# A change to a kernel

A Trainium2 kernel in Tile. Each change is traced through the code before it is run; then its result is given, and at the end why.

## The inputs

From the reference program:

~~~python
D_MODEL = 1024
BATCH = 1
SEQ = 256
DEPTH = 2
HEAD_DIM = 64
A_HEADS = 6
B_HEADS = 5
C_HEADS = 5
MIX_WIDTH = (A_HEADS + B_HEADS + C_HEADS) * HEAD_DIM
DILATED_PATTERNS = ((128, 1), (512, 4), (2048, 16))
MLA_Q_RANK = 256
MLA_KV_RANK = 128
MLA_NOPE_DIM = 64
MLA_ROPE_DIM = 32
MLA_V_DIM = HEAD_DIM
IDX_HEADS = 8
IDX_DIM = 64
IDX_ROPE_DIM = 32
TOPK_MAX = 256
D_FF = 2816
MACARON_WEIGHT = 0.5
N_BUCKETS = 32
MAX_DISTANCE = 128
ROPE_THETA = 10000.0
QBLOCK = 128
RMS_EPS = 1e-6
N_MOD = 9
NEG_INF = -1e30
IN_SPLITS = (A_HEADS * HEAD_DIM, A_HEADS * HEAD_DIM, A_HEADS * HEAD_DIM,
             MLA_Q_RANK, MLA_KV_RANK, MLA_ROPE_DIM,
             C_HEADS * HEAD_DIM, C_HEADS * HEAD_DIM, C_HEADS * HEAD_DIM,
             IDX_HEADS * IDX_DIM, IDX_DIM, IDX_HEADS)
IN_WIDTH = sum(IN_SPLITS)
kernel_name = 'hybrid_dilated_mla_dsa_macaron_adaln'
~~~

The reference program's inputs, by name, type and shape:

~~~text
x: float32 [1, 256, 1024]
c: float32 [1, 1024]
positions: int32 [1, 256]
rel_bias: float32 [32, 11]
ada_w: float32 [2, 1024, 9216]
ada_b: float32 [2, 9216]
norm_ffn1: float32 [2, 1024]
ffn1_w_gu: float32 [2, 1024, 5632]
ffn1_w_down: float32 [2, 2816, 1024]
norm_mix: float32 [2, 1024]
w_in: float32 [2, 1024, 3112]
mla_q_norm: float32 [2, 256]
mla_w_uq: float32 [2, 256, 480]
mla_kv_norm: float32 [2, 128]
mla_w_ukv: float32 [2, 128, 640]
idx_k_norm: float32 [2, 64]
w_out: float32 [2, 1024, 1024]
norm_ffn2: float32 [2, 1024]
ffn2_w_gu: float32 [2, 1024, 5632]
ffn2_w_down: float32 [2, 2816, 1024]
final_norm: float32 [1024]
~~~

## The kernel

This version passes the check below. Parts that the changes do not touch are left out, as marked.

~~~python
from contextlib import ExitStack
import numpy as np
import concourse.bass as bass
import concourse.tile as tile
from concourse import mybir
from concourse._compat import with_exitstack
from concourse.masks import make_identity
F32 = mybir.dt.float32
F32R = mybir.dt.float32r
I32 = mybir.dt.int32
AF = mybir.ActivationFunctionType
ALU = mybir.AluOpType
PSUM = bass.MemoryType.PSUM
DRAM = bass.MemoryType.DRAM
P = 128
DEPTH = 2
D = 1024
KD = D // P
T = 256
NT = T // P
DFF = 2816
NB = DFF // 256
# ... lines 23 to 28 stand in the diff
QA, KA, VA, CQ, CKV, KR, QC, KC, VC, IQ, IK, IW = (
    0, 384, 768, 1152, 1408, 1536, 1568, 1888, 2208, 2528, 3040, 3104)
# ... lines 31 to 36 stand in the diff
            0.0010000000474974513, 0.000562341301701963, 0.0003162277571391314, 0.00017782794020604342]
BUCKET_FIRST = [0, 1, 2, 3, 4, 5, 6, 7, 8, 9, 10, 11, 12, 13, 14, 15,
                16, 19, 21, 24, 27, 31, 35, 40, 46, 52, 59, 67, 77, 87, 99, 113]
def ada_unit(l, v, i):
    return ("kc", "ada_w", l, (2 * i, 2 * i + 2), [(v * D, D)])
def gu_unit(name, l, b, side):
    if b == 0:
        return ("kc", name, l, (4 * side, 4 * side + 4), [(0, 256), (DFF, 256)])
    return ("ck", name, l, (0, KD), [(side * DFF + b * 256, 256)])
def dn_unit(name, l, b):
    return ("kc", name, l, (2 * b, 2 * b + 2), [(0, D)])
def win_unit(l, kind, ks, segs):
# ... lines 49 to 69 stand in the diff
    w = w[ks[0] * P:ks[1] * P]
    w = np.concatenate([w[:, c:c + n] for c, n in segs], axis=1)
    nk = ks[1] - ks[0]
    if kind == "kc":
        return w.reshape(nk, P, -1).transpose(1, 0, 2).reshape(P, -1)
    return w.reshape(nk, P, -1, P).transpose(1, 2, 0, 3).reshape(P, -1)
def g1_units(l):
    segs = [(CQ, 384), (IK, 64), (KR, 32), (IW, 8)]
    return [win_unit(l, "kc", (0, 4), segs), win_unit(l, "kc", (4, 8), segs)]
def g2_units(l):
# ... lines 80 to 88 left out
class Stream:
    def __init__(self):
        self.units = []
    def add(self, u):
# ... lines 93 to 95 left out
@with_exitstack
def trunk(ctx, tc, stream, x, cols, rows, positions, rel_bias, ada_b, final_norm, onehot, addc, inv, out, order):
    nc = tc.nc
    V, S, G, PE, SY = nc.vector, nc.scalar, nc.gpsimd, nc.tensor, nc.sync
    cst = ctx.enter_context(tc.tile_pool(name="cst", bufs=1))
    wk = ctx.enter_context(tc.tile_pool(name="wk", bufs=2))
    ps = ctx.enter_context(tc.tile_pool(name="ps", bufs=4, space=PSUM))
    dr = ctx.enter_context(tc.tile_pool(name="dr", bufs=1, space=DRAM))
    off = [0]
    cnt = [0]
# ... lines 106 to 128 stand in the diff
        return ps.tile([P, 512], F32, tag="A", name=nm("pa"))
    def mm3(o, a, b, asl, bsl, first, last):
        ah, al = a
        bh, bl = b
        PE.matmul(o, ah[asl], bh[bsl], start=first, stop=False)
        PE.matmul(o, ah[asl], bl[bsl], start=False, stop=False)
        PE.matmul(o, al[asl], bh[bsl], start=False, stop=last)
# ... lines 136 to 144 stand in the diff
    invt = cst.tile([P, 16], F32, name="invt")
    SY.dma_start(invt, bass.AP(tensor=inv.tensor, offset=inv.offset, ap=[[0, P], [1, 16]]))
    ident = cst.tile([P, P], F32, name="ident")
# ... lines 148 to 155 stand in the diff
    V.memset(mhalf, -0.5)
    invn = cst.tile([P, 3], F32, name="invn")
    for i, w in enumerate((256, 128, 64)):
        V.memset(invn[:, i:i + 1], 1.0 / w)
    cond = cst.tile([P, KD], F32, name="cond")
    S.activation(cond, colt[:, 0:8], AF.Silu)
    def rsqrt(dst, src):
        G.tensor_tensor(dst, src, mhalf[:, :src.shape[1]], op=ALU.pow)
    cosf = cst.tile([P, NT, 32], F32, name="cosf")
    sinf = cst.tile([P, NT, 32], F32, name="sinf")
    def rope_tables():
        pos = cst.tile([P, NT], F32, name="pos")
        V.tensor_copy(pos, pos_i)
        a = cst.tile([P, NT, 16], F32, name="rt_a")
        k = cst.tile([P, NT, 16], F32, name="rt_k")
        kh = cst.tile([P, NT, 16], F32, name="rt_kh")
        kl = cst.tile([P, NT, 16], F32, name="rt_kl")
        for t in range(NT):
            V.tensor_scalar(a[:, t], invt, pos[:, t:t + 1], None, op0=ALU.mult)
        magic = 1.5 * 2.0 ** 23
        two_pi = 2.0 * np.pi
        def bits(v, n):
            e = np.floor(np.log2(abs(v)))
            q = 2.0 ** (e - n + 1)
            return float(np.round(v / q) * q)
        c1 = bits(two_pi, 11)
        c2 = bits(two_pi - c1, 11)
        c3 = float(np.float32(two_pi - c1 - c2))
        V.tensor_scalar(k, a, 1.0 / two_pi, None, op0=ALU.mult)
        V.tensor_scalar(k, k, magic, None, op0=ALU.add)
        V.tensor_scalar(k, k, -magic, None, op0=ALU.add)
        V.tensor_scalar(kh, k, 1.0 / 4096.0, None, op0=ALU.mult)
        V.tensor_scalar(kh, kh, magic, None, op0=ALU.add)
        V.tensor_scalar(kh, kh, -magic, None, op0=ALU.add)
        V.tensor_scalar(kh, kh, 4096.0, None, op0=ALU.mult)
        V.tensor_sub(kl, k, kh)
        for m, c in ((kh, c1), (kl, c1), (kh, c2), (kl, c2), (k, c3)):
            V.scalar_tensor_tensor(a, m, -c, a, op0=ALU.mult, op1=ALU.add)
        lim = 3.1415925
        V.tensor_scalar(a, a, lim, -lim, op0=ALU.min, op1=ALU.max)
        V.tensor_scalar(k, a, -1.0, None, op0=ALU.mult)
        V.tensor_tensor(kl, a, k, op=ALU.max)
        V.tensor_scalar(kl, kl, -1.0, float(np.pi / 2), op0=ALU.mult, op1=ALU.add)
        S.activation(sinf[:, :, 16:32], a, AF.Sin)
# ... lines 200 to 230 stand in the diff
                PE.matmul(p, flip, s[:, j * 512:(j + 1) * 512], start=True, stop=True)
                V.tensor_copy(biasm[:, 4 * q + 2 * j:4 * q + 2 * j + 2, :], p.rearrange("p (h j) -> p h j", h=2))
    class Ada:
        def __init__(self, l, v):
            self.l, self.v, self.i = l, v, 0
# ... lines 236 to 249 stand in the diff
        def finish(self):
            l, v, acc = self.l, self.v, self.acc
            if v in (G1, G2, G3):
                hi, lo = split(acc)
                g = wk.tile([P, D], F32, tag="gate", name=nm("gate"), bufs=1)
                for j in range(2):
                    p = psB()
                    js = slice(j * 512, (j + 1) * 512)
                    PE.matmul(p, ones_r, hi[:, js], start=True, stop=False)
                    PE.matmul(p, ones_r, lo[:, js], start=False, stop=True)
                    S.activation(g[:, js], p, AF.Copy, scale=(1.0 if v == G2 else 0.5))
                mods[l, v] = g
# ... lines 262 to 275 stand in the diff
        def __init__(self, jobs, parts):
            self.q = [Ada(*j) for j in jobs]
            self.n = 4 * len(jobs)
            self.parts, self.i = parts, 0
        def run(self):
            for _ in range(spread(self.n, self.parts, self.i)):
                self.q[0].step()
                if self.q[0].i == 4:
                    self.q.pop(0)
            self.i += 1
    def rstd_of(t, z):
        ss = wk.tile([P, 4], F32, tag="ss", name=nm("ss"), bufs=4)
        for j in range(2):
            js = slice(j * 512, (j + 1) * 512)
            S.activation(z[:, js], h[t][:, js], AF.Square, scale=1.0 / 32.0, accum_out=ss[:, j:j + 1])
# ... lines 291 to 297 stand in the diff
        for j in range(2):
            js = slice(j * 512, (j + 1) * 512)
            if j == 0:
# ... lines 301 to 315 stand in the diff
                    S.activation(o, pp[j][:, c * P:(c + 1) * P], AF.Identity, bias=sh[:, k:k + 1], scale=a[:, k:k + 1])
            zz = z[:, j * 512:(j + 1) * 512].rearrange("p (c t) -> p c t", c=4)
# ... lines 318 to 345 stand in the diff
    def ffn(l, wgu, wdn, nT, norm_fns, jobs, gate_v, first=False):
        acc = [[None, None], [None, None]]
        skew = 2
        gu_units_, dn_units_, act = {}, {}, {}
        def get_gu(b):
            if b not in gu_units_:
                gg = split_unit(load(gu_unit(wgu, l, b, 0)), 2048)
                uu = split_unit(load(gu_unit(wgu, l, b, 1)), 2048)
                gu_units_[b] = (gg, uu)
            return gu_units_[b]
        def gu_mm(p, f):
            gg, uu = get_gu(f // 2)
            for w, o in ((gg[f % 2], 0), (uu[f % 2], 256)):
                for k in range(KD):
                    mm3(p[:, o:o + T], w, (nT[0][:, k], nT[1][:, k]), (slice(None), slice(k * P, (k + 1) * P)),
                        slice(None), k == 0, k == KD - 1)
        def gu_rows(t):
            p = psB()
            ws = [w for side in get_gu(0) for w in side]
            for k in range(KD):
                a = [n[:, k, t * P:(t + 1) * P] for n in nT]
                cs = slice((k % 2) * 512, (k % 2 + 1) * 512)
                mm3(p, a, ws[k // 2], slice(None), (slice(None), cs), k == 0, k == KD - 1)
            sil = wk.tile([P, T], F32, tag="sil", name=nm("sil"))
            S.activation(sil, p[:, 0:256], AF.Silu)
            pr = wk.tile([P, T], F32, tag="pr", name=nm("pr"))
            V.tensor_tensor(pr, sil, p[:, 256:512], op=ALU.mult)
            return pr
        def gu_act(p, f):
            sil = wk.tile([P, T], F32, tag="sil", name=nm("sil"))
            S.activation(sil, p[:, 0:256], AF.Silu)
            pr = wk.tile([P, T], F32, tag="pr", name=nm("pr"))
            V.tensor_tensor(pr, sil, p[:, 256:512], op=ALU.mult)
            ch = chunk_tile()
# ... lines 380 to 388 stand in the diff
        for f in range(2):
            p = psB()
            for t in range(NT):
                PE.transpose(p[:, t * P:(t + 1) * P], pr[t][:, f * P:(f + 1) * P], ident)
            act[f] = chunk_tile()
            S.copy(act[f][0], p[:, 0:T])
            V.tensor_sub(act[f][1], p[:, 0:T], act[f][0].bitcast(F32))
        for b in range(NB):
            get_gu(b)
            for f in (2 * b, 2 * b + 1):
# ... lines 399 to 420 stand in the diff
        t1 = ta[:, 0:32 * g].rearrange("p (g d) -> p g d", g=g)
        t2 = tb[:, 0:32 * g].rearrange("p (g d) -> p g d", g=g)
        V.tensor_tensor(t1, xv, cosf[:, t, None, :].to_broadcast([P, g, 32]), op=ALU.mult)
        V.tensor_tensor(t2[:, :, 0:16], xv[:, :, 16:32], sinf[:, t, None, 0:16].to_broadcast([P, g, 16]), op=ALU.mult)
        V.tensor_tensor(t2[:, :, 16:32], xv[:, :, 0:16], sinf[:, t, None, 16:32].to_broadcast([P, g, 16]), op=ALU.mult)
        V.tensor_add(xv, t1, t2)
    def mixer(l, nT, norm_fns, jobs):
        sl = slice(None)
        gains = wk.tile([P, 448], F32, tag="gains", name=nm("gains"), bufs=1)
        SY.dma_start(gains, bass.AP(tensor=rows.tensor, offset=rows.offset + l * 448, ap=[[0, P], [1, 448]]))
        def tok_proj(p, t, ws, w0, width):
            k = 0
            nk = sum(n for _, n in ws)
            for w, n in ws:
                for i in range(n):
                    a = (nT[0][:, k, t * P:(t + 1) * P], nT[1][:, k, t * P:(t + 1) * P])
                    wv = w0(i)
                    PE.matmul(p, a[0], w[0][:, wv], start=(k == 0), stop=False)
                    PE.matmul(p, a[0], w[1][:, wv], start=False, stop=False)
                    PE.matmul(p, a[1], w[0][:, wv], start=False, stop=(k == nk - 1))
                    k += 1
        def kc_split(units):
            ws = []
            for u in units:
                n = unit_len(u)
                nk = u[3][1] - u[3][0]
                for w in split_unit(load(u), n):
                    ws.append((w, nk // 2))
            return ws, n // nk
        def tok_full(t, units_ws, width):
            p = psA()
            tok_proj(p[:, 0:width], t, units_ws, lambda i: slice(i * width, (i + 1) * width), width)
# ... lines 453 to 458 left out
        for t in range(NT):
            p = tok_full(t, w1, wd1)
            st = wk.tile([P, 12], F32, tag="st", name=nm("st"), bufs=2)
            cc = wk.tile([P, 488], F32, tag="cc", name=nm("cc"), bufs=2)
            for i, (a, b) in enumerate(((0, 256), (256, 384), (384, 448))):
                S.activation(cc[:, a:b], p[:, a:b], AF.Square, accum_out=st[:, i:i + 1])
            V.tensor_tensor(st[:, 3:6], st[:, 0:3], invn, op=ALU.mult)
            V.tensor_scalar(st[:, 6:9], st[:, 3:6], EPS, None, op0=ALU.add)
            rsqrt(st[:, 9:12], st[:, 6:9])
            for i, (a, b) in enumerate(((0, 256), (256, 384), (384, 448))):
                V.scalar_tensor_tensor(cc[:, a:b], p[:, a:b], st[:, 9 + i:10 + i], gains[:, a:b],
                                       op0=ALU.mult, op1=ALU.mult)
            S.copy(cc[:, 448:480], p[:, 448:480])
# ... lines 472 to 478 stand in the diff
        tok = []
        for t in range(NT):
            tk = wk.tile([P, D], F32, tag="tok", name=nm("iqq"))
            p = tok_full(t, w2, wd2)
# ... lines 483 to 491 stand in the diff
            for i in range(3):
                PE.transpose(p[:, i * P:(i + 1) * P], cqk[t][:, i * P:(i + 1) * P], ident)
# ... lines 494 to 500 stand in the diff
                PE.transpose(p[:, i * P:(i + 1) * P], tok[t][:, i * P:(i + 1) * P], ident)
            S.copy(iqT[:, :, t * P:(t + 1) * P], p.rearrange("p (c t) -> p c t", c=4))
        work = wk.tile([P, 384], F32, tag="work", name=nm("work"), bufs=1)
        msk = wk.tile([P, 384], F32R, tag="msk", name=nm("msk"), bufs=1)
        causal = biasm[:, nbias - 1, :]
        for hh in range(IDXH):
            hs = slice((hh % 2) * 64, (hh % 2) * 64 + 64)
# ... lines 508 to 514 stand in the diff
                V.scalar_tensor_tensor(work[:, a:b], rel[:, a:b], cqk[t][:, 480 + hh:481 + hh],
                                       other if hh == 0 else work[:, a:b], op0=ALU.mult, op1=ALU.add)
        m8 = wk.tile([P, 2, 8], F32, tag="m8", name=nm("m8"), bufs=1)
        for r in range(TOPK // 8):
            for t, (a, b) in enumerate(((0, 128), (128, 384))):
# ... lines 520 to 540 stand in the diff
        def wchunk(p, w, c0):
            for k in range(KD):
# ... lines 543 to 549 stand in the diff
            cw += split_unit(load(u), 2048)
        qkC = qk_tiles()
        for i in range(5):
            p = psA()
            wchunk(p, cw[i], 0)
            if i < 2:
                S.activation(qkC[i], p[:, 0:256], AF.Copy, scale=0.125)
                continue
            for half in range(2):
                src = p[half * 64:half * 64 + 64, 0:256]
                s = 2 * i + half
                if s < CH:
                    S.activation(qkC[s // 2][(s % 2) * 64:(s % 2) * 64 + 64, :], src, AF.Copy, scale=0.125)
                else:
# ... lines 564 to 570 stand in the diff
            tok_proj(p[:, 128:320], t, cv, lambda i: slice(i * 192, (i + 1) * 192), 192)
            S.copy(vC[:, t, 0:320], p[:, 0:320])
        otok = []
        def head(qT, kT, v, hv, bias, use_mask, hout):
            p = psB()
            PE.matmul(p[:, 0:128], qT[:, 0:128], kT[:, 0:128], start=True, stop=not use_mask)
            if use_mask:
                PE.matmul(p[:, 0:128], identr, msk[:, 0:128], start=False, stop=True)
            PE.matmul(p[:, 128:384], qT[:, 128:256], kT[:, 0:256], start=True, stop=not use_mask)
            if use_mask:
                PE.matmul(p[:, 128:384], identr, msk[:, 128:384], start=False, stop=True)
            neg = wk.tile([P, 384], F32, tag="neg", name=nm("neg"), bufs=2)
            sm = wk.tile([P, 6], F32, tag="sm", name=nm("sm"), bufs=4)
            for t, (a, b) in enumerate(((0, 128), (128, 384))):
                V.tensor_tensor_reduce(out=neg[:, a:b], in0=p[:, a:b], in1=bias[:, 128:256] if t == 0 else bias,
                                       op0=ALU.add, op1=ALU.min, scale=-1.0, scalar=3.0e38, accum_out=sm[:, t:t + 1])
            pe = wk.tile([P, 384], F32, tag="pe", name=nm("pe"), bufs=2)
            for t, (a, b) in enumerate(((0, 128), (128, 384))):
                S.activation(pe[:, a:b], neg[:, a:b], AF.Exp, bias=sm[:, t:t + 1], scale=-1.0,
                             accum_out=sm[:, 2 + t:3 + t])
            V.reciprocal(sm[:, 4:6], sm[:, 2:4])
            pt = psB()
            for i in range(3):
                PE.transpose(pt[:, i * P:(i + 1) * P], pe[:, i * P:(i + 1) * P], ident)
            pT = wk.tile([P, 384], F32, tag="pT", name=nm("pT"), bufs=2)
# ... lines 596 to 599 left out
            hv = slice(hv * HD, (hv + 1) * HD)
            PE.matmul(p[:, 384:448], pT[:, 0:128], v[:, 0, hv], start=True, stop=True)
            PE.matmul(p[:, 448:512], pT[:, 128:256], v[:, 0, hv], start=True, stop=False)
            PE.matmul(p[:, 448:512], pT[:, 256:384], v[:, 1, hv], start=False, stop=True)
            if not otok:
                for t in range(NT):
                    otok.append(wk.tile([P, D], F32, tag="tok", name=nm("otok")))
            for t in range(NT):
                V.tensor_scalar(otok[t][:, hout * HD:(hout + 1) * HD], p[:, 384 + t * HD:448 + t * HD],
                                sm[:, 4 + t:5 + t], None, op0=ALU.mult)
        qkB = []
        for hh in range(BH):
            p = psB()
# ... lines 613 to 625 stand in the diff
            S.activation(qkA[j], p[:, 0:256], AF.Copy, scale=0.125)
            V.tensor_copy(qkA[3 + j], p[:, 256:512])
        def headB(i):
            head(qkB[i][:, 0:256], qkB[i][:, 256:512], vB, i, causal, False, AH + i)
        def headC(i):
            hs = slice((i % 2) * 64, (i % 2) * 64 + 64)
            head(qkC[i // 2][hs, :], qkC[3 + i // 2][hs, :], vC, i, biasm[:, AH + i, :], True, AH + BH + i)
        def headA(i):
            hs = slice((i % 2) * 64, (i % 2) * 64 + 64)
            head(qkA[i // 2][hs, :], qkA[3 + i // 2][hs, :], vA, i, biasm[:, i, :], False, i)
        a_chunk(0)
        headB(0)
        headB(1)
        a_chunk(1)
        headB(2)
        headB(3)
# ... lines 642 to 650 stand in the diff
        for i in range(1, CH):
            headC(i)
        acc = [[psA() for _ in range(2)] for _ in range(NT)]
        seq = [c for pr in WO_ORDER for c in pr]
        oT, wo = {}, {}
        def prep(ci):
# ... lines 657 to 663 stand in the diff
            chn = chunk_tile()
# ... lines 665 to 697 stand in the diff
        r = rstd_of(t, z)
        for j in range(2):
            js = slice(j * 512, (j + 1) * 512)
            V.scalar_tensor_tensor(z[:, js], h[t][:, js], r, fn[:, js], op0=ALU.mult, op1=ALU.mult)
            SY.dma_start(out[t * P:(t + 1) * P, js], z[:, js])
def shape_tables():
    i = np.arange(512)
    d = 255 - i
    bucket = np.searchsorted(np.asarray(BUCKET_FIRST), np.maximum(d, 0), side="right") - 1
    onehot = ((bucket[None, :] == np.arange(32)[:, None]) & (d >= 0)[None, :]).astype(np.float32)
    cnt = (d >= 0) * ((d <= 128).astype(int) + (d % 4 == 0) + (d % 16 == 0))
    la = np.where(cnt > 0, np.log(np.maximum(cnt, 1)), NEG).astype(np.float32)
    lc = np.where(d >= 0, 0.0, NEG).astype(np.float32)
    return onehot, np.stack([la] * AH + [lc] * (CH + 1))
def build(order, arrays, out_shape):
    import concourse.bacc as bacc
    nc = bacc.Bacc("TRN2", target_bir_lowering=False, num_devices=1)
# ... lines 715 to 721 stand in the diff
_STREAM_LEN = DEPTH * (D * 9 * D + 2 * (D * 2 * DFF + DFF * D) + D * IN_W + D * D + 256 * 480 + 128 * 640)
def kernel(**inputs):
    from concourse.bass_utils import run_bass_kernel_spmd
    inp = {n: np.asarray(a) for n, a in inputs.items()}
# ... lines 726 to 732 stand in the diff
        "positions": inp["positions"].reshape(NT, P).T, "rel_bias": inp["rel_bias"], "ada_b": inp["ada_b"],
        "final_norm": inp["final_norm"], "onehot": onehot, "addc": addc,
        "inv": np.asarray(ROPE_INV, np.float32),
    }
    specs = {n: (a.shape, a.dtype) for n, a in arrays.items()}
    specs["stream"] = ((_STREAM_LEN,), np.float32)
    order = []
    nc = build(order, specs, (T, D))
    stream = np.empty(_STREAM_LEN, np.float32)
    o = 0
    for u in order:
        d = unit_data(u, inp)
# ... lines 745 to 748 left out
    feeds = {f"in_{n}_dram": np.ascontiguousarray(a) for n, a in arrays.items()}
    r = run_bass_kernel_spmd(nc, [feeds], core_ids=[0])
    return r.results[0]["out_0_dram"].reshape(1, T, D)
~~~

## The check

Each version is built for the chip and then run in the instruction-level simulator with its race detector on. The run must end, and the outputs must be finite and agree with the reference within bounds. A version can fail by a data race, a semaphore race, a deadlock, NaN or inf, wrong values, a read of memory that it has not written, or a refusal by the build. The simulator fills memory that was never written with NaN and refuses most reads of bytes that still belong to an earlier tile. Tile gives a tile its slot at its first write; tiles of one tag take their slots in the order in which the code first writes them, while other ready work may be reordered; a deadlock over slots is found when the kernel is built.

## Change 1, to the kernel above

~~~diff
--- before.py
+++ after.py
@@ -23,6 +23,7 @@
 HD = 64
 AH, BH, CH = 6, 5, 5
 EPS = 1e-6
+HP = 400
 NEG = -1e30
 TOPK = T // 4
 IDXH = 8
@@ -31,6 +32,8 @@
 IN_W = 3112
 G1W = 488
 SH1, SC1, G1, SH2, SC2, G2, SH3, SC3, G3 = range(9)
+MOD_COLS = (SH1, SC1, SH2, SC2, SH3, SC3)
+NCOLS = 8 + DEPTH * 24 + DEPTH * len(MOD_COLS) * KD
 ROPE_INV = [1.0, 0.5623413324356079, 0.3162277638912201, 0.17782793939113617,
             0.10000000149011612, 0.05623413249850273, 0.03162277489900589, 0.017782794311642647,
             0.009999999776482582, 0.005623413249850273, 0.003162277629598975, 0.0017782794311642647,
@@ -49,21 +52,21 @@
     return (kind, "w_in", l, ks, segs)
 def wo_unit(l, c0, c1):
     return ("rows", "w_out", l, (c0, c1), [(0, D)])
-def up_unit(l):
-    return ("up", "mla", l, None, None)
+def up_unit(l, part):
+    return ("up", part, l, None, None)
 def unit_len(u):
     kind, name, l, ks, segs = u
     if kind == "up":
-        return 2 * 480 + 640
+        return 2 * 480 if name == "uq" else 640
     if kind == "rows":
         return 2 * D
     return (ks[1] - ks[0]) * sum(n for _, n in segs)
 def unit_data(u, inp):
     kind, name, l, ks, segs = u
+    if kind == "up" and name == "uq":
+        return inp["mla_w_uq"][l].reshape(2, P, 480).transpose(1, 0, 2).reshape(P, -1)
     if kind == "up":
-        uq = inp["mla_w_uq"][l].reshape(2, P, 480).transpose(1, 0, 2).reshape(P, -1)
-        ukv = inp["mla_w_ukv"][l].reshape(P, BH, 2, HD).transpose(0, 2, 1, 3).reshape(P, -1)
-        return np.concatenate([uq, ukv], axis=1)
+        return inp["mla_w_ukv"][l].reshape(P, BH, 2, HD).transpose(0, 2, 1, 3).reshape(P, -1)
     w = inp[name][l]
     if kind == "rows":
         return np.concatenate([w[c * P:(c + 1) * P] for c in ks], axis=1)
@@ -106,23 +109,31 @@
     def nm(s):
         cnt[0] += 1
         return f"{s}_{cnt[0]}"
-    def load(u):
+    def load(u, tag="raw"):
         n = unit_len(u)
-        t = wk.tile([P, 2048], F32, tag="raw", name=nm("raw"), bufs=3)
+        if tag == "raw":
+            t = wk.tile([P, 2048], F32, tag="raw", name=nm("raw"), bufs=3)
+        else:
+            t = x4(nm("up"))
         SY.dma_start(t[:, :n], stream[off[0]:off[0] + P * n].rearrange("(p n) -> p n", p=P))
         off[0] += P * n
         order.append(u)
         return t
-    def split(src):
+    def x4(name, dt=F32):
+        return wk.tile([P, D], dt, tag="x4", name=name, bufs=9)
+    def split(src, big=False):
         n = src.shape[1]
-        hi = wk.tile([P, 1024], F32R, tag="hi", name=nm("hi"), bufs=6)
-        lo = wk.tile([P, 1024], F32R, tag="lo", name=nm("lo"), bufs=6)
+        if big:
+            hi, lo = x4(nm("xhi"), F32R), x4(nm("xlo"), F32R)
+        else:
+            hi = wk.tile([P, 1024], F32R, tag="hi", name=nm("hi"), bufs=6)
+            lo = wk.tile([P, 1024], F32R, tag="lo", name=nm("lo"), bufs=6)
         S.copy(hi[:, :n], src)
         V.tensor_sub(lo[:, :n], src, hi[:, :n].bitcast(F32))
         return hi, lo
-    def split_unit(t, n):
+    def split_unit(t, n, big=False):
         h = n // 2
-        return [split(t[:, 0:h]), split(t[:, h:n])]
+        return [split(t[:, 0:h], big), split(t[:, h:n], big)]
     def psB():
         return ps.tile([P, 512], F32, tag="B", name=nm("pb"))
     def psA():
@@ -136,9 +147,8 @@
     h = []
     for t in range(NT):
         ht = cst.tile([P, D], F32, name=f"h{t}")
-        SY.dma_start(ht, x[t * P:(t + 1) * P, :])
         h.append(ht)
-    colt = cst.tile([P, 56], F32, name="colt")
+    colt = cst.tile([P, NCOLS], F32, name="colt")
     SY.dma_start(colt, cols)
     pos_i = cst.tile([P, NT], I32, name="pos_i")
     SY.dma_start(pos_i, positions)
@@ -148,8 +158,10 @@
     make_identity(nc, ident)
     identr = cst.tile([P, P], F32R, name="identr")
     V.tensor_copy(identr, ident)
-    ones_f = cst.tile([P, P], F32, name="ones_f")
+    ones_f = wk.tile([P, T], F32, tag="sil", name="ones_f")[:, 0:P]
     V.memset(ones_f, 1.0)
+    ones_c = cst.tile([P, 1], F32, name="ones_c")
+    V.memset(ones_c, 1.0)
     ones_r = cst.tile([P, P], F32R, name="ones_r")
     V.tensor_copy(ones_r, ones_f)
     mhalf = cst.tile([P, 4], F32, name="mhalf")
@@ -200,31 +212,30 @@
         S.activation(cosf[:, :, 0:16], kl, AF.Sin)
         V.tensor_copy(cosf[:, :, 16:32], cosf[:, :, 0:16])
         V.tensor_scalar(sinf[:, :, 0:16], sinf[:, :, 16:32], -1.0, None, op0=ALU.mult)
-    rope_tables()
     nbias = AH + CH + 1
     biasm = cst.tile([P, nbias, T], F32, name="biasm")
     def bias_tables():
         rb = cst.tile([32, nbias], F32, name="rb")
         V.memset(rb, 0.0)
-        SY.dma_start(rb[:, 0:AH + CH], rel_bias)
-        oh = wk.tile([P, D], F32, tag="acc", name="oh")
-        SY.dma_start(oh[0:32, 0:512], onehot)
-        SY.dma_start(oh[32:32 + nbias, 512:1024], addc)
+        G.dma_start(rb[:, 0:AH + CH], rel_bias)
+        oh = wk.tile([P, D], F32, tag="tok", name="oh")
+        G.dma_start(oh[0:32, 0:512], onehot)
+        G.dma_start(oh[32:32 + nbias, 512:1024], addc)
         p = psB()
         PE.matmul(p[0:nbias, :], rb, oh[0:32, 0:512], start=True, stop=True)
-        g = wk.tile([P, D], F32, tag="acc", name="gtab")
-        SY.dma_start(g[0:nbias, 512:1024], addc)
+        g = wk.tile([P, D], F32, tag="tok", name="gtab")
+        G.dma_start(g[0:nbias, 512:1024], addc)
         V.tensor_add(g[0:nbias, 0:512], p[0:nbias, :], g[0:nbias, 512:1024])
         scr = dr.tile([nbias, 512], F32, name="scr")
-        SY.dma_start(scr, g[0:nbias, 0:512])
+        G.dma_start(scr, g[0:nbias, 0:512])
         flip = wk.tile([P, T], F32, tag="sil", name="flip")[:, 0:P]
         G.memset(flip, 0.0)
         G.affine_select(out=flip, in_=flip, compare_op=ALU.not_equal, fill=1.0, base=-(P - 1),
                         pattern=[[1, P]], channel_multiplier=1)
         src = scr[:, :]
         for q in range(nbias // 4):
-            s = wk.tile([P, D], F32, tag="acc", name=nm("brev"))
-            SY.dma_start(s.rearrange("p (h j) -> p h j", h=4),
+            s = wk.tile([P, D], F32, tag="tok", name=nm("brev"))
+            G.dma_start(s.rearrange("p (h j) -> p h j", h=4),
                          bass.AP(tensor=src.tensor, offset=src.offset + q * 4 * 512, ap=[[1, P], [512, 4], [1, T]]))
             for j in range(2):
                 p = psB()
@@ -236,14 +247,20 @@
             self.acc = None
         def step(self):
             l, v, i = self.l, self.v, self.i
+            gate = v in (G1, G2, G3)
             if i == 0:
-                self.acc = wk.tile([P, D], F32, tag="acc", name=nm("acc"))
-                G.memset(self.acc, 0.0)
-                SY.dma_start(self.acc[0:1, :], ada_b[l:l + 1, v * D:(v + 1) * D])
+                self.acc = x4(nm("acc"))
+                if gate:
+                    G.memset(self.acc, 0.0)
+                    G.dma_start(self.acc[0:1, :], ada_b[l:l + 1, v * D:(v + 1) * D])
             raw = load(ada_unit(l, v, i))
             for kk in range(2):
-                V.scalar_tensor_tensor(self.acc, raw[:, kk * D:(kk + 1) * D], cond[:, 2 * i + kk:2 * i + kk + 1],
-                                       self.acc, op0=ALU.mult, op1=ALU.add)
+                k = 2 * i + kk
+                src = raw[:, kk * D:(kk + 1) * D]
+                if k == 0 and not gate:
+                    V.tensor_scalar(self.acc, src, cond[:, 0:1], None, op0=ALU.mult)
+                else:
+                    V.scalar_tensor_tensor(self.acc, src, cond[:, k:k + 1], self.acc, op0=ALU.mult, op1=ALU.add)
             self.i += 1
             if self.i == 4:
                 self.finish()
@@ -262,14 +279,15 @@
                 return
             p = psB()
             for k in range(KD):
-                PE.matmul(p[:, k:k + 1], acc[:, k * P:(k + 1) * P], ones_f[:, 0:1], start=True, stop=True)
-            m = wk.tile([P, KD], F32, tag="modc", name=nm("modc"), bufs=4)
+                PE.matmul(p[:, k:k + 1], acc[:, k * P:(k + 1) * P], ones_c, start=True, stop=True)
+            m = wk.tile([P, KD], F32, tag="modc", name=nm("modc"), bufs=8)
+            b = MOD_COLS.index(v)
+            b0 = 8 + DEPTH * 24 + (l * len(MOD_COLS) + b) * KD
+            V.tensor_add(m, p[:, 0:KD], colt[:, b0:b0 + KD])
             if v in (SC1, SC2, SC3):
                 s = {SC1: 0, SC2: 1, SC3: 2}[v]
                 gc = colt[:, 8 + 24 * l + 8 * s:16 + 24 * l + 8 * s]
-                V.scalar_tensor_tensor(m, p[:, 0:KD], 1.0, gc, op0=ALU.add, op1=ALU.mult)
-            else:
-                V.tensor_copy(m, p[:, 0:KD])
+                V.scalar_tensor_tensor(m, m, 1.0, gc, op0=ALU.add, op1=ALU.mult)
             mods[l, v] = m
     mods = {}
     class Jobs:
@@ -291,7 +309,7 @@
         V.scalar_tensor_tensor(ss[:, 2:3], ss[:, 0:1], EPS, ss[:, 1:2], op0=ALU.add, op1=ALU.add)
         rsqrt(ss[:, 3:4], ss[:, 2:3])
         return ss[:, 3:4]
-    def norm_tile(t, nT, a, sh):
+    def norm_a(t, bank=None):
         z = wk.tile([P, D], F32, tag="tok", name=nm("z"))
         r = rstd_of(t, z)
         pp = []
@@ -301,15 +319,17 @@
                 V.tensor_scalar(z[:, js], h[t][:, js], r, None, op0=ALU.mult)
             else:
                 S.activation(z[:, js], h[t][:, js], AF.Copy, scale=r)
-            p = psB()
+            p = (bank or psB)()
             for c in range(4):
                 PE.transpose(p[:, c * P:(c + 1) * P], z[:, j * 512 + c * P:j * 512 + (c + 1) * P], ident)
             pp.append(p)
+        return z, pp
+    def norm_b(t, nT, z, pp, a, sh):
         for j in range(2):
             for c in range(4):
                 k = 4 * j + c
                 o = z[:, k * P:(k + 1) * P]
-                if c % 2 == 0:
+                if j == 0:
                     V.tensor_scalar(o, pp[j][:, c * P:(c + 1) * P], a[:, k:k + 1], sh[:, k:k + 1],
                                     op0=ALU.mult, op1=ALU.add)
                 else:
@@ -318,28 +338,25 @@
             hs = nT[0][:, 4 * j:4 * j + 4, t * P:(t + 1) * P]
             S.copy(hs, zz)
             V.tensor_sub(nT[1][:, 4 * j:4 * j + 4, t * P:(t + 1) * P], zz, hs.bitcast(F32))
-    def norm(l, vsc, vsh):
+    def norm(l, vsc, vsh, early=None):
         nT = [wk.tile([P, KD, T], F32R, tag=f"nT{i}", name=nm("nT"), bufs=1) for i in range(2)]
-        return nT, [lambda t=t: norm_tile(t, nT, mods[l, vsc], mods[l, vsh]) for t in range(NT)]
-    def residual(t, acc, g):
-        z = wk.tile([P, D], F32, tag="tok", name=nm("rz"))
-        for j in range(2):
-            js = slice(j * 512, (j + 1) * 512)
-            V.tensor_tensor(z[:, js], acc[t][j], g[:, js], op=ALU.mult)
-            V.tensor_add(h[t][:, js], h[t][:, js], z[:, js])
-    def rowacc(acc, t, a, w, first, last):
-        ah, al = a
-        wh, wl = w
+        def one(t):
+            with tc.high_priority(offset=HP):
+                z, pp = norm_a(t) if early is None else early[t]
+                norm_b(t, nT, z, pp, mods[l, vsc], mods[l, vsh])
+        return nT, [lambda t=t: one(t) for t in range(NT)]
+    def residual(t, j, acc, g):
+        z = wk.tile([P, T * 2], F32, tag="rz", name=nm("rz"))
+        js = slice(j * 512, (j + 1) * 512)
+        with tc.high_priority(offset=HP):
+            V.tensor_tensor(z, acc[t][j], g[:, js], op=ALU.mult)
+            V.tensor_add(h[t][:, js], h[t][:, js], z)
+    def rowacc(acc, t, js_, a, w, first, last):
         ts_ = slice(t * P, (t + 1) * P)
-        for j in range(2):
-            js = slice(j * 512, (j + 1) * 512)
-            PE.matmul(acc[t][j], ah[:, ts_], wh[:, js], start=first, stop=False)
-        for j in range(2):
-            js = slice(j * 512, (j + 1) * 512)
-            PE.matmul(acc[t][j], ah[:, ts_], wl[:, js], start=False, stop=False)
-        for j in range(2):
-            js = slice(j * 512, (j + 1) * 512)
-            PE.matmul(acc[t][j], al[:, ts_], wh[:, js], start=False, stop=last)
+        for x, y in ((0, 0), (0, 1), (1, 0)):
+            for j in js_:
+                PE.matmul(acc[t][j], a[x][:, ts_], w[y][:, j * 512:(j + 1) * 512],
+                          start=first and x + y == 0, stop=last and x == 1)
     def chunk_tile():
         return (wk.tile([P, T], F32R, tag="chh", name=nm("chh"), bufs=6),
                 wk.tile([P, T], F32R, tag="chl", name=nm("chl"), bufs=6))
@@ -380,9 +397,8 @@
             S.copy(ch[0], pr)
             V.tensor_sub(ch[1], pr, ch[0].bitcast(F32))
             act[f] = ch
-        def down(f, ts_):
-            for t in ts_:
-                rowacc(acc, t, act[f], dn_units_[f // 2][f % 2], f == 0, f == 2 * NB - 1)
+        def down(f, t, js_):
+            rowacc(acc, t, js_, act[f], dn_units_[f // 2][f % 2], f == 0, f == 2 * NB - 1)
         for t in range(NT):
             norm_fns[t]()
         pr = [gu_rows(t) for t in range(NT)]
@@ -399,22 +415,26 @@
                 if b:
                     p = psB()
                     gu_mm(p, f)
-                    gu_act(p, f)
-            dn_units_[b] = split_unit(load(dn_unit(wdn, l, b)), 2048)
+                    with tc.high_priority(offset=HP):
+                        gu_act(p, f)
+            dn_units_[b] = split_unit(load(dn_unit(wdn, l, b)), 2048, b >= NB - skew)
             jobs.run()
-            if b == 3 and first:
+            if b == 6 and first:
                 bias_tables()
+                rope_tables()
             if b == 1:
                 for t in range(NT):
                     for j in range(2):
                         acc[t][j] = psA()
-            if 1 <= b <= NB - skew:
-                for f in (2 * b - 2, 2 * b - 1):
-                    down(f, range(NT))
-        for t in range(NT):
-            for f in range(2 * (NB - skew), 2 * NB):
-                down(f, [t])
-            residual(t, acc, mods[l, gate_v])
+            for bd in ([NB - skew - 1] if b == NB - 1 else [b - 1] if 1 <= b < NB - skew else []):
+                for f in (2 * bd, 2 * bd + 1):
+                    for t in range(NT):
+                        down(f, t, range(2))
+        for t in range(NT):
+            for j in range(2):
+                for f in range(2 * (NB - skew), 2 * NB):
+                    down(f, t, [j])
+                residual(t, j, acc, mods[l, gate_v])
     def rope_inplace(xv, t, g):
         ta = wk.tile([P, T], F32, tag="sil", name=nm("ta"))
         tb = wk.tile([P, T], F32, tag="pr", name=nm("tb"))
@@ -472,7 +492,7 @@
             S.activation(cc[:, 480:488], p[:, 480:488], AF.Copy, scale=float(IDXH ** -0.5 * HD ** -0.5))
             rope_inplace(bass.AP(tensor=cc.tensor, offset=cc[:, 384:385].offset, ap=[cc[:, 384:385].ap[0], [64, 2], [1, 32]]), t, 2)
             cqk.append(cc)
-            rep = wk.tile([P, 2, HD], F32, tag="rep", name=nm("rep"), bufs=2)
+            rep = wk.tile([P, T], F32, tag="sil", name=nm("rep"))[:, 0:P].rearrange("p (a b) -> p a b", a=2)
             V.tensor_copy(rep, cc[:, None, 384:448].to_broadcast([P, 2, HD]))
             ikr.append(rep)
         w2, wd2 = kc_split(g2_units(l))
@@ -483,9 +503,11 @@
             S.copy(tk[:, 0:512], p)
             rope_inplace(tk[:, 0:512].rearrange("p (g d) -> p g d", g=8)[:, :, 0:32], t, 8)
             tok.append(tk)
-        up = load(up_unit(l))
-        cT = wk.tile([P, 3, T], F32, tag="cT", name=nm("cT"), bufs=1)
-        ikT = wk.tile([P, T], F32, tag="ikT", name=nm("ikT"), bufs=1)
+        uq = load(up_unit(l, "uq"), "acc")
+        ukv = load(up_unit(l, "ukv"), "acc")
+        c4 = x4(nm("cT"))
+        cT = c4[:, 0:768].rearrange("p (c t) -> p c t", c=3)
+        ikT = c4[:, 768:1024]
         for t in range(NT):
             ts_ = slice(t * P, (t + 1) * P)
             p = psB()
@@ -494,7 +516,7 @@
             PE.transpose(p[:, 384:512], ikr[t].rearrange("p a b -> p (a b)"), ident)
             S.copy(cT[:, :, ts_], p[:, 0:384].rearrange("p (c t) -> p c t", c=3))
             V.tensor_copy(ikT[:, ts_], p[:, 384:512])
-        iqT = wk.tile([P, 4, T], F32, tag="iqT", name=nm("iqT"), bufs=1)
+        iqT = x4(nm("iqT")).rearrange("p (c t) -> p c t", c=4)
         for t in range(NT):
             p = psB()
             for i in range(4):
@@ -508,7 +530,7 @@
             p = psB()
             PE.matmul(p[:, 0:128], iqT[hs, hh // 2, 0:128], ikT[hs, 0:128], start=True, stop=True)
             PE.matmul(p[:, 128:384], iqT[hs, hh // 2, 128:256], ikT[hs, 0:256], start=True, stop=True)
-            rel = wk.tile([P, 384], F32, tag="rel", name=nm("rel"), bufs=2)
+            rel = wk.tile([P, 384], F32, tag="neg", name=nm("rel"), bufs=2)
             S.activation(rel, p[:, 0:384], AF.Relu)
             for t, (a, b) in enumerate(((0, 128), (128, 384))):
                 other = causal[:, 128:256] if t == 0 else causal
@@ -520,21 +542,21 @@
                 V.max(m8[:, t], work[:, a:b])
                 V.match_replace(work[:, a:b], m8[:, t], work[:, a:b], -3.4e38)
         V.tensor_scalar(msk, work, -3.2e38, -(2.0 ** 100), op0=ALU.is_gt, op1=ALU.mult)
-        ktok, vB = [], wk.tile([P, NT, 384], F32, tag="v", name=nm("vB"), bufs=2)
+        ktok, vB = [], x4(nm("vB"))[:, 0:768].rearrange("p (t c) -> p t c", t=NT)
         for t in range(NT):
             ts_ = slice(t * P, (t + 1) * P)
             p = psA()
             for i in range(2):
-                PE.matmul(p[:, 0:480], cT[:, i, ts_], up[:, i * 480:(i + 1) * 480], start=(i == 0), stop=(i == 1))
+                PE.matmul(p[:, 0:480], cT[:, i, ts_], uq[:, i * 480:(i + 1) * 480], start=(i == 0), stop=(i == 1))
             S.activation(tok[t][:, 512:992], p[:, 0:480], AF.Copy, scale=float(96 ** -0.5))
             rope_inplace(tok[t][:, 512:992].rearrange("p (g d) -> p g d", g=BH)[:, :, 64:96], t, BH)
             kt = wk.tile([P, 480], F32, tag="ktok", name=nm("ktok"), bufs=2)
             ktv = kt.rearrange("p (g d) -> p g d", g=BH)
             p = psA()
-            PE.matmul(p[:, 0:320], cT[:, 2, ts_], up[:, 960:1280], start=True, stop=True)
+            PE.matmul(p[:, 0:320], cT[:, 2, ts_], ukv[:, 0:320], start=True, stop=True)
             S.copy(ktv[:, :, 0:64], p[:, 0:320].rearrange("p (g d) -> p g d", g=BH))
             p = psA()
-            PE.matmul(p[:, 0:320], cT[:, 2, ts_], up[:, 1280:1600], start=True, stop=True)
+            PE.matmul(p[:, 0:320], cT[:, 2, ts_], ukv[:, 320:640], start=True, stop=True)
             S.copy(vB[:, t, 0:320], p[:, 0:320])
             V.tensor_copy(ktv[:, :, 64:96], cqk[t][:, None, 448:480].to_broadcast([P, BH, 32]))
             ktok.append(kt)
@@ -543,7 +565,7 @@
                 mm3(p[:, c0:c0 + 256], w, (nT[0][:, k], nT[1][:, k]), (sl, slice(k * P, (k + 1) * P)), sl,
                     k == 0, k == KD - 1)
         def qk_tiles():
-            return [wk.tile([P, T], F32, tag="qk", name=nm("qk"), bufs=10) for _ in range(6)]
+            return [c for n in ("q", "k") for x in [x4(nm(n))] for c in (x[:, 0:256], x[:, 256:512], x[:, 512:768])]
         cu = c_units(l)
         cw = []
         for u in cu[:3]:
@@ -564,7 +586,7 @@
                     j = s - CH
                     V.tensor_copy(qkC[3 + j // 2][(j % 2) * 64:(j % 2) * 64 + 64, :], src)
         cv = [(w, 4) for w in split_unit(load(cu[3]), 8 * 192)]
-        vC = wk.tile([P, NT, 384], F32, tag="v", name=nm("vC"), bufs=2)
+        vC = x4(nm("vC"))[:, 0:768].rearrange("p (t c) -> p t c", t=NT)
         for t in range(NT):
             p = psA()
             tok_proj(p[:, 0:128], t, [(cw[5], 8)], lambda i: slice(i * 128, (i + 1) * 128), 128)
@@ -613,13 +635,15 @@
             for t in range(NT):
                 PE.transpose(p[0:96, t * P:(t + 1) * P], tok[t][:, 512 + hh * 96:512 + (hh + 1) * 96], ident)
                 PE.transpose(p[0:96, 256 + t * P:256 + (t + 1) * P], ktok[t][:, hh * 96:(hh + 1) * 96], ident)
-            qk = wk.tile([96, 512], F32, tag="qkB", name=nm("qkB"), bufs=5)
+            qk = wk.tile([96, 512], F32, tag="qkB", name=nm("qkB"), bufs=3)
             S.copy(qk, p[0:96, :])
             qkB.append(qk)
         au = a_units(l)
         qkA = qk_tiles()
         def a_chunk(j):
             w = split_unit(load(au[j]), 2048)
+            if j < 2:
+                jobs.run()
             p = psA()
             wchunk(p, w[0], 0)
             wchunk(p, w[1], 256)
@@ -642,9 +666,8 @@
         a_chunk(2)
         headB(4)
         headC(0)
-        jobs.run()
         av, wda = kc_split(av_units(l))
-        vA = wk.tile([P, NT, 384], F32, tag="v", name=nm("vA"), bufs=2)
+        vA = x4(nm("vA"))[:, 0:768].rearrange("p (t c) -> p t c", t=NT)
         for t in range(NT):
             p = tok_full(t, av, wda)
             S.copy(vA[:, t, :], p[:, 0:384])
@@ -657,7 +680,7 @@
             c = seq[ci]
             if ci % 2 == 0:
                 u = wo_unit(l, *WO_ORDER[ci // 2])
-                wo[ci], wo[ci + 1] = split_unit(load(u), 2048)
+                wo[ci], wo[ci + 1] = split_unit(load(u), 2048, ci == 6)
             p = psB()
             for t in range(NT):
                 PE.transpose(p[:, t * P:(t + 1) * P], otok[t][:, c * P:(c + 1) * P], ident)
@@ -665,33 +688,39 @@
             S.copy(chn[0], p[:, 0:256])
             V.tensor_sub(chn[1], p[:, 0:256], chn[0].bitcast(F32))
             oT[ci] = chn
-        def wout(ci, tt):
-            for t in tt:
-                rowacc(acc, t, oT[ci], wo[ci], ci == 0, ci == 7)
+        def wout(ci, t, js_):
+            rowacc(acc, t, js_, oT[ci], wo[ci], ci == 0, ci == 7)
         for ci in range(5):
             headA(ci)
             prep(ci)
-            wout(ci, range(NT))
+            for t in range(NT):
+                wout(ci, t, range(2))
         headA(5)
         for ci in range(5, 8):
             prep(ci)
-        wout(5, range(NT))
-        for t in range(NT):
-            for ci in (6, 7):
-                wout(ci, [t])
-            residual(t, acc, mods[l, G2])
-    start = Jobs([(0, SC1), (0, SH1)], 1)
+        for t in range(NT):
+            for j in range(2):
+                for ci in (5, 6, 7):
+                    wout(ci, t, [j])
+                residual(t, j, acc, mods[l, G2])
+    start = Jobs([(0, SC1), (0, SH1)], 2)
     start.run()
+    for t in range(NT):
+        SY.dma_start(h[t], x[t * P:(t + 1) * P, :])
+    early = [norm_a(t, psA) for t in range(NT)]
+    start.run()
+    plan = {(0, 1): [(0, G1), (0, SC2), (0, SH2), (0, SC3)], (0, 2): [(0, SH3), (0, G2)],
+            (0, 3): [(0, G3), (1, SC1), (1, SH1), (1, SC2), (1, SH2)],
+            (1, 1): [(1, G1), (1, SC3), (1, SH3)], (1, 2): [(1, G2)], (1, 3): [(1, G3)]}
     for l in range(DEPTH):
-        nT, fns = norm(l, SC1, SH1)
-        ffn(l, "ffn1_w_gu", "ffn1_w_down", nT, fns,
-            Jobs([(l, G1), (l, SC2), (l, SH2), (l, SC3), (l, SH3)], NB), G1, l == 0)
+        nT, fns = norm(l, SC1, SH1, early)
+        early = None
+        ffn(l, "ffn1_w_gu", "ffn1_w_down", nT, fns, Jobs(plan[l, 1], NB), G1, l == 0)
         nT, fns = norm(l, SC2, SH2)
-        mixer(l, nT, fns, Jobs([(l, G2)], 1))
+        mixer(l, nT, fns, Jobs(plan[l, 2], 2))
         nT, fns = norm(l, SC3, SH3)
-        nxt = [(l + 1, SC1), (l + 1, SH1)] if l + 1 < DEPTH else []
-        ffn(l, "ffn2_w_gu", "ffn2_w_down", nT, fns, Jobs([(l, G3)] + nxt, NB), G3)
-    fn = wk.tile([P, D], F32, tag="acc", name="fn")
+        ffn(l, "ffn2_w_gu", "ffn2_w_down", nT, fns, Jobs(plan[l, 3], NB), G3)
+    fn = x4("fn")
     SY.dma_start(fn, bass.AP(tensor=final_norm.tensor, offset=final_norm.offset, ap=[[0, P], [1, D]]))
     for t in range(NT):
         z = wk.tile([P, D], F32, tag="tok", name=nm("fz"))
@@ -715,7 +744,7 @@
     aps = {n: nc.dram_tensor(f"in_{n}_dram", s, mybir.dt.from_np(np.dtype(t)), kind="ExternalInput").ap()
            for n, (s, t) in arrays.items()}
     o = nc.dram_tensor("out_0_dram", out_shape, F32, kind="ExternalOutput").ap()
-    with tile.TileContext(nc) as tc:
+    with tile.TileContext(nc, schedule_with_timeline_sim=True) as tc:
         trunk(tc, aps["stream"], aps["x"], aps["cols"], aps["rows"], aps["positions"], aps["rel_bias"],
               aps["ada_b"], aps["final_norm"], aps["onehot"], aps["addc"], aps["inv"], o, order)
     return nc
@@ -726,7 +755,8 @@
     onehot, addc = shape_tables()
     cols = np.concatenate(
         [inp["c"].reshape(KD, P).T]
-        + [inp[n][l].reshape(KD, P).T for l in range(DEPTH) for n in ("norm_ffn1", "norm_mix", "norm_ffn2")], axis=1)
+        + [inp[n][l].reshape(KD, P).T for l in range(DEPTH) for n in ("norm_ffn1", "norm_mix", "norm_ffn2")]
+        + [inp["ada_b"][l, v * D:(v + 1) * D].reshape(KD, P).T for l in range(DEPTH) for v in MOD_COLS], axis=1)
     rows = np.concatenate([inp["mla_q_norm"], inp["mla_kv_norm"], inp["idx_k_norm"]], axis=1)
     arrays = {
         "x": inp["x"].reshape(T, D), "cols": cols, "rows": rows,
~~~

### Trace

1. Hunks, in order.
 - `HP`, `MOD_COLS`, `NCOLS`; `up_unit` split into uq (960 columns) and ukv (640).
 - `load` gains a tag; `x4` is one tag of 9 slots of 4 KiB; `split(..., big)` can use it.
 - The x DMAs move; `colt` widens to `NCOLS`; `ones_f` moves to tag "sil"; `ones_c` is new.
 - `rope_tables` and `bias_tables` run later; table DMAs move to G, tiles to tag "tok".
 - Ada: no memset for column vectors, bias from `colt`, "modc" 8 slots.
 - `norm_tile` becomes `norm_a`/`norm_b`, optionally in psA; `residual` per half with tag "rz"; `rowacc` takes halves.
 - `down` order changes; the last two down units are big.
 - Mixer: rep in "sil"; uq, ukv, cT/ikT, iqT, vB, qk, vC, vA in "x4"; rel in "neg"; "qkB" 5 to 3; jobs inside `a_chunk`; wout order; a job plan; timeline scheduling; host columns.

2. Stream. uq gives 128·960 = 256·480 words and ukv 128·640, as `_STREAM_LEN` counts. Modulations: layer 0 has SC1, SH1 (start), G1, SC2, SH2, SC3, then SH3, G2, then G3: nine. Layer 1 has SC1, SH1, SC2, SH2 in plan (0,3), then G1, SC3, SH3, G2, G3: nine. Each is produced before its norm or residual. The body of `spread` is left out; run counts equal the parts (2, 11, 2). The length agrees.

3. Column bias. `NCOLS` = 8+48+96 = 152. The last `b0` is 56+11·8 = 144, ending at 152. The host appends l outer, v in `MOD_COLS` inner, each `reshape(KD, P).T`, so column k, partition p is ada_b[k·128+p], the layout of `p[:, k:k+1]`. For SC, (m+1)·gc follows the add. The dropped memset: at k=0 `V.tensor_scalar(self.acc, src, cond[:, 0:1]...)` writes all 1024 columns before the first accumulation. Gates keep memset plus row DMA. `ones_c` is memset whole. Nothing unwritten is read.

4. Space, since the page on SBUF gives about 208 KiB usable (212992 B). Freed: acc 8192, cT 3072, ikT 1024, iqT 4096, rep 1024, rel 3072, v 6144, qk 10240, qkB 4096, ones_f 512 = 41472. Added: x4 36864, rz 4096, modc 128, colt 384, ones_c 4 (32 padded) = 41476 to 41504. Total after: cst about 23840. wk: raw/hi/lo 73728, x4 36864, sil+pr 4096, gate 4096, modc+ss 320, tok 8192, nT 16384, rz 4096, chunks 12288, gains 1792, st+cc 4000, work+msk+m8 3136, neg+sm 3168, pe+pT 6144, ktok 3840, qkB 6144 = 188288. Sum 212128; padding small tiles to 32 B adds some 250. It fits by a few hundred bytes, and exceeds the earlier version by at most 32 B.

5. "x4" in an ffn. b=9 and b=10 each take four tiles (two hi, two lo): 8, plus one Ada accumulator: 9. Could a second accumulator block? The old one is released by its own finish (matmuls or a split), which needs none of the later x4 tiles. Plan (0,3), 20 steps in 11 parts, has this worst case. All eight are freed by the final downs, before the mixer's uq. No cycle.

6. "x4" in the mixer. uq, ukv, c4, iqT, vB = 5; the first three and iqT die after the indexer and ktok. Then qC, kC, vC: 4 live with vB. Ada acc 5, qA, kA 6 or 7, vA 7. The big `wo` pair at ci=6 wants 4: by then headB and headC are finished, leaving qA, kA, vA, so 7. qk slices: indices 0..2 are q and 3..5 are k, matching `qkC[3 + i // 2]`. Head 4 reads only partitions 0..63 of slice 2, the half written. Closed.

7. Down order. b=1..8 run units 0..7; b=9 none; b=10 unit 8; then units 9, 10 per (t, j). Every f from 0 to 21 appears once per bank, f=0 with start first, f=21 with stop last. Chunk slots at b=10: f 16..21 = 6 of 6, with 14, 15 released by b=8. hi slots at b=10: unit 8 holds 2, gu 10 takes 4 after gu 9's matmuls. In plan (1,3), G3 may finish at b=10 and want one more hi slot: gu 10's matmuls precede and free four. No deadlock. `rowacc` gives hh, hl, lh with start only at x+y==0 and stop at x==1: the same sum.

8. rep in "sil", two slots. rep0 and rep1 hold both, while the next loop's `rope_inplace(tk...)` wants `ta` in "sil" earlier in code than the transposes of `ikr[t]`. Cycle? Those transposes need cqk, rep, `ident` and a psB slot. The w2 `tok_full` uses psA, and its `S.copy(tk[:, 0:512], p)` does not wait for rope. PE can therefore reach the ikr transposes with both ropes pending; they release the reps, then `ta` gets a slot. Earlier, t=1's `ta` is released before rep1, so rep0 plus one suffices. The transposes are ready work that may be scheduled ahead, so this closes, with a dependence on that reordering.

9. "qkB" with 3 slots. Five are written before headB(0) in code. Copies 3 and 4 wait, holding two psB banks. headB(0) needs `p`, a third; its two score matmuls release qkB[0], copy 3 goes, a bank frees. SH3's finish may hold the fourth bank, freed by `V.tensor_add(m, p...)`. otok needs the "tok" slots of `tok[t]`, freed by transposes hh=3, 4, which land in PSUM without a qkB slot. headB(1) frees copy 4 likewise. No cycle.

10. Early norm. h is DMAed before `norm_a`. Four psA tiles fill tag A, two z tiles fill "tok". The second `start.run()` uses only psB, and `norm_b` frees all before acc's first write at b=1. `bias_tables` at b=6 finds "tok" free: oh and g release before the brev tiles need them. `flip` leaves one "sil" slot for gu_act. Tables are first used in the mixer.

11. Operands. G DMAs touch SBUF and DRAM only; no GpSimd PSUM access is added. The brev read reaches 11·512+127+255 = 6014 of 6144 words. The scr write and read are on one queue; the page on DMA engines says a queue does not order them, so a semaphore is needed. Both go through the tile's tensor, which Tile tracks. Moving issue from SY to G removes no dependence edge.

12. Gates and mods. "gate" has one slot: G2 is written in the mixer after G1's residual; G3 after G2's. "modc": the ninth tile, layer 1 SC2, needs layer 0 SC1, dead since the first norm. "neg" is shared by rel and neg, same shape, rel dead after its two uses.

13. Weighing. No fault followed through. The riskiest access is rope's `ta` behind rep0 and rep1 in "sil", closed by `PE.transpose(p[:, 384:512], ikr[t]...)`, which does not depend on that rope. The 3-slot qkB is next, then the narrow space margin. Residual risk is a slot deadlock or lack of space at build; the forecast is a pass.

Verdict before the run: it passes the check (chance of passing: 80 in 100).

### Result

The version passed the check.

## Why change 1 passed

A near version deadlocked:

~~~text
DeadlockException: Deadlock detected!
Tile gains_1336_7859 (needed by I-7860, InstDMACopy from kernel.py::450) is waiting for a slot of tag 'gains' of pool 'wk' (bufs=1); all of that tag's slots are held by gains_353_2232.
Tile oh_1382 (needed by I-1383, InstDMACopy from kernel.py::222) is waiting for a slot of tag 'tok' of pool 'wk' (bufs=2); all of that tag's slots are held by z_12_147, z_8_129.
Tile pb_21_182 (needed by I-183, InstMatmult from kernel.py::282) is waiting for a slot of tag 'B' of pool 'ps' (bufs=4); all of that tag's slots are held by pb_10_136, pb_11_142, pb_14_154, pb_15_160.
[cut]
~~~

From that version to this one:

~~~diff
--- before.py
+++ after.py
@@ -310,5 +310,5 @@
         rsqrt(ss[:, 3:4], ss[:, 2:3])
         return ss[:, 3:4]
-    def norm_a(t):
+    def norm_a(t, bank=None):
         z = wk.tile([P, D], F32, tag="tok", name=nm("z"))
         r = rstd_of(t, z)
@@ -320,5 +320,5 @@
             else:
                 S.activation(z[:, js], h[t][:, js], AF.Copy, scale=r)
-            p = psB()
+            p = (bank or psB)()
             for c in range(4):
                 PE.transpose(p[:, c * P:(c + 1) * P], z[:, j * 512 + c * P:j * 512 + (c + 1) * P], ident)
@@ -708,5 +708,5 @@
     for t in range(NT):
         SY.dma_start(h[t], x[t * P:(t + 1) * P, :])
-    early = [norm_a(t) for t in range(NT)]
+    early = [norm_a(t, psA) for t in range(NT)]
     start.run()
     plan = {(0, 1): [(0, G1), (0, SC2), (0, SH2), (0, SC3)], (0, 2): [(0, SH3), (0, G2)],
~~~

The place most easily broken is the early norm. `norm_a` fills four PSUM banks with transposes, and only `norm_b` frees them. `norm_b` needs `mods[l, vsh]`, which the second `start.run()` produces, and that finish takes a bank with `p = psB()`. `early = [norm_a(t, psA) for t in range(NT)]` keeps the two apart: the transposes sit in tag "A", and tag "B" stays open. "A" is next needed by `acc`, created at `b == 1`, after `norm_fns[t]()`.

The near version called `norm_a(t)`, so both rows took `psB`. Its message names this pair: `pb_21_182`, needed by the matmul I-183, waits while all four "B" slots are held by `pb_10_136`, `pb_11_142`, `pb_14_154` and `pb_15_160`. The `nm` counter fits: z 8, ss 9, banks 10 and 11; z 12, ss 13, banks 14 and 15; acc 16, raw 17 to 20, then pb 21 for SH1. The cycle is bank, SH1, `norm_b`, bank.

The "tok" line is downstream: `oh_1382` waits for z tiles that `norm_b` would release. The "gains" line is likely downstream too. The deciding rule, that once all of a tag's slots are held one of them must be released before its next tile's first write, is shown by the message. The build stops there, so nothing reaches a chip.

The trace in hindsight. The forecast was right. Step 10 decided it: "The second `start.run()` uses only psB, and `norm_b` frees all before acc's first write at b=1." That is the separation the near version lacked, though step 13 ranked the "sil" and "qkB" slots as riskier.

Recounted: 41472 B freed, 41476 B added, 188288 + 23840 = 212128 B, largest scratch index 6014, `NCOLS` 152.

The pass settles, for this build, the slot doubts in steps 8 and 9 and the narrow space margin in step 4. Step 2 rested on the left-out body of `spread`; the counters in the message fit four steps per run for `start`. Step 8 rested on ready work being reordered.

To carry over. When part of a norm is hoisted ahead of the job that computes its scale and shift, count the PSUM slots that its unread results hold, and check that the job's own bank comes from a tag those results do not fill.
